# A change to a kernel

A Trainium2 kernel in raw Bass. Each change is traced through the code before it is run; then its result is given, and at the end why.

## The inputs

From the reference program:

~~~python
D_MODEL = 1024
BATCH = 1
SEQ = 512
DEPTH = 1
RET_HEADS = 4
RET_DK = 128
RET_DV = 256
RET_CHUNK = 128
ROPE_BASE = 10000.0
ATT_PATTERNS = ((128, 1), (512, 4), (2048, 16))
ATT_GROUPS = 3
ATT_HEADS_PER_GROUP = 4
ATT_HEADS = ATT_GROUPS * ATT_HEADS_PER_GROUP
ATT_DH = 128
ATT_QBLOCK = 128
REL_BUCKETS = 32
REL_MAX_EXACT = REL_BUCKETS // 2
REL_MAX_DIST = 2048
N_EXPERTS = 32
TOP_K = 4
D_EXPERT = D_MODEL
SWIGLU_LIMIT = 7.0
SWIGLU_ALPHA = 1.702
MOE_BLOCK = 128
EPS = 1e-6
GN_EPS = 1e-5
RET_QK_W = RET_HEADS * RET_DK
RET_V_W = RET_HEADS * RET_DV
ATT_W = ATT_HEADS * ATT_DH
ATT_OUT_W = ATT_HEADS_PER_GROUP * ATT_DH
IN_SPLITS = (RET_QK_W, RET_QK_W, RET_V_W, RET_V_W, ATT_W, ATT_W, ATT_W, D_MODEL, D_MODEL)
IN_W = 9728
MIX_WIDTH = D_MODEL
DA_HEADS = 4
DA_QK_DIM = 64
DA_V_DIM = 2 * DA_QK_DIM
DA_WIDTH = DA_HEADS * DA_V_DIM
GLA_HEADS = 4
GLA_V_DIM = 64
GLA_K_DIM = GLA_V_DIM // 2
GLA_WIDTH = GLA_HEADS * GLA_V_DIM
GLA_GATE_RANK = 16
GLA_GATE_NORM = 16.0
def setup_inputs(seed=0):
    out = dict(first_inputs(seed))
    for name, value in second_inputs(seed + 1).items():
        if name != "x":
            out[name + "_2"] = value
    for name, value in third_inputs(seed + 2).items():
        if name != "x":
            out[name + "_3"] = value
    return out
def setup_inputs(seed=0):
    import zlib
    import numpy as np
    out = dict(_drawn_inputs(seed))
    spreads = {}
    factors = {'b_mlp1': 5.074,
     'b_mlp2': 5.02,
     'rwkv_k_k_3': 6.966,
     'rwkv_ln_w_3': 8.0,
     'rwkv_ln_b_3': 8.0,
     'norm_final_3': 2.692}
    for name, (base, spread) in spreads.items():
        noise = np.random.default_rng([zlib.crc32(name.encode()), seed]).standard_normal(out[name].shape)
        drawn = base * np.exp(spread * noise) if base else spread * noise
        out[name] = jnp.asarray(drawn.astype(out[name].dtype))
    for name, factor in factors.items():
        out[name] = (out[name] * factor).astype(out[name].dtype)
    return out
~~~

## The kernel

This version passes the check below. Parts that the changes do not touch are left out, as marked.

~~~python
import math
from contextlib import ExitStack
from dataclasses import dataclass
from typing import Callable
import numpy as np
import concourse.bass as bass
from concourse import mybir
F32 = mybir.dt.float32
F32R = mybir.dt.float32r
I32 = mybir.dt.int32
ALU = mybir.AluOpType
ACT = mybir.ActivationFunctionType
AX = mybir.AxisListType.X
P = 128
D = 1024
S = 512
# ... lines 17 to 54 left out
class Kit:
    def __init__(self, nc, ctx, A, out, stream):
# ... lines 57 to 61 left out
        self.ones = self.sb(ctx, "ones", [P, P])
        self.ps = ctx.enter_context(nc.psum_tensor("psum", [P, 8, 512], F32))
# ... lines 64 to 75 left out
        self.loads, self.loads_n = self.sem("loads"), 0
# ... lines 77 to 114 left out
    def act_root_table(self, scratch):
        self.act_link(self.nc.scalar.activation(scratch[:, 0:1], self.ones[:, 0:1], ACT.Sqrt))
# ... lines 117 to 146 left out
def linear(K, stage, kind, src, per_unit, act=None, dve=None, act_runs_ahead=2):
# ... lines 148 to 214 left out
        self.K, self.nc = K, K.nc
# ... lines 216 to 261 left out
        K, nc = self.K, self.nc
# ... lines 263 to 303 left out
        K, n, x = self.K, self.first, self.part_of(0)
# ... lines 305 to 313 left out
class SplitWeights(SplitAhead):
    def __init__(self, K, stage, last=None):
# ... lines 316 to 340 left out
    def used(self, ins, place):
# ... lines 342 to 349 left out
    def tiles(self, pe, n, pair, out, count=2):
        nk = self.K.stream.chunks[n][0][3].shape[1]
        for r0, nr, place in self.halves[n]:
            if (n, place) in self.K.multiplied:
                continue
            if n in self.K.split_whole:
# ... lines 356 to 365 left out
                self.used(ins, place)
# ... lines 367 to 374 left out
            self.used(ins, place)
# ... lines 376 to 386 left out
def linear_split(K, stage, kind, src, per_unit, act=None, dve=None, act_runs_ahead=2, paired=True, tiles=None,
# ... lines 388 to 401 left out
    with ExitStack() as ctx:
# ... lines 403 to 488 left out
        def tensor(pe):
            if lead:
                lead.tensor(pe)
            for j in range(units):
# ... lines 493 to 500 left out
                for i in range(j * per, (j + 1) * per):
# ... lines 502 to 514 left out
                    if n in K.split_whole:
# ... lines 516 to 527 left out
                        W.used(ins, place)
# ... lines 529 to 543 left out
                    W.used(ins, place)
# ... lines 545 to 548 left out
        def scalar(sc, follow=None):
# ... lines 550 to 561 left out
        def vector(ve, follow=None):
# ... lines 563 to 603 left out
    def __init__(self, K, name, vectors, ctx, cols=None):
        self.K, self.vectors, self.at, r = K, vectors, {}, 0
# ... lines 606 to 618 left out
        K, r = self.K, self.n
# ... lines 620 to 624 left out
class Norm:
    def __init__(self, K, name, ctx, scale, shift, dst=None, pair=None, xn=None, junk=None):
        self.K, self.nc, self.scale, self.shift, self.dst, self.pair = K, K.nc, scale, shift, dst, pair
        self.name, n_ = name, lambda s: K.sem(f"{name}_{s}")
# ... lines 629 to 648 left out
    def act_tiles(self, sc):
# ... lines 650 to 655 left out
        def root(t):
            sc.wait_ge(self.var, t + 1)
            nc.scalar.activation(self.sd[:, t:t + 1], ss[:, 0, t:t + 1], ACT.Sqrt, scale=1.0 / D).then_inc(self.root, 1)
        def scale(t):
            if t in self.scaled_by_act:
                sc.wait_ge(self.inverted, t + 1)
                nc.scalar.activation(self.xn[:, t, :], x[:, t, :], ACT.Copy, scale=ss[:, 1, t:t + 1])\
                    .then_inc(self.normed_act, 1)
        square(0)
        for t in range(NT):
# ... lines 666 to 668 left out
            if t in (1, 2):
                scale(t - 1)
# ... lines 671 to 734 left out
    def act_scale(self, out, k):
        bias = self.shift[:, k:k + 1] if self.shift is not None else 0.0
        return self.nc.scalar.activation(out, self.K.ps[:, k, :], ACT.Identity, scale=self.scale[:, k:k + 1], bias=bias)
# ... lines 738 to 752 left out
    def dve_evac(self, ve):
# ... lines 754 to 758 left out
        for k in range(KD):
            g = self.scale[:, k:k + 1]
# ... lines 761 to 777 left out
class Modulation:
    def __init__(self, K, stage, ctx, c_cols, bias_cols, bias, gates, mods, gains, vector, sections, chunk, part_banks,
                 total_banks):
        self.K, self.nc, self.c, self.bias_cols, self.bias = K, K.nc, c_cols, bias_cols, bias
        self.gates, self.mods, self.gains, self.sections, self.chunk = gates, mods, gains, sections, chunk
        self.part_banks, self.total_banks = part_banks, total_banks
        n_ = lambda s: K.sem(f"{stage}_{s}")
        self.sig_done, self.cs_done, self.evac, self.loaded = n_("sig"), n_("cs"), n_("evac"), n_("loaded")
# ... lines 786 to 797 left out
    def sp_bias(self, sp):
        for s in self.sections:
            if s in (4, 10):
                sp.dma_start(self.gates[:, s // 6, :], self.bias[s * 512:s * 512 + D].rearrange("(a n) -> a n", a=1)
                             .partition_broadcast(P)).then_inc(self.loaded, 16)
    def act_begin(self, sc):
        self.nc.scalar.activation(self.cv, self.c, ACT.Sigmoid).then_inc(self.sig_done, 1)
    def dve_constants(self, ve):
        K, nc = self.K, self.nc
# ... lines 807 to 819 left out
        K, ahead = self.K, len(self.part_banks)
# ... lines 821 to 842 left out
    def dve_section(self, ve, i):
        K, nc, out, s = self.K, self.nc, self.total(i), self.sections[i]
        sec, half = s // 2, s % 2
        ve.wait_ge(self.summed, i + 1)
        if sec in (2, 5):
            ve.wait_ge(self.loaded, 16 * self.gate_loads)
            gate = self.gates[:, sec // 3, half * 512:(half + 1) * 512]
            nc.vector.tensor_tensor(gate, gate, out, ALU.add).then_inc(self.evac, 1)
# ... lines 851 to 867 left out
def enter(K, C, M, norm, onward):
# ... lines 869 to 871 left out
    with nc.Block() as block:
# ... lines 873 to 913 left out
        def _(ve):
            nc.vector.memset(K.ones[:, :], 1.0)
# ... lines 916 to 927 left out
        self.K, self.nc, self.gain = K, K.nc, gain
        n_ = lambda s: K.sem(f"{name}_{s}")
# ... lines 930 to 972 left out
def leave_and_enter(K, C, key, C3, dst, pair, xg, tile, bias, lam, M):
    nc = K.nc
    n_ = lambda s: K.sem(f"turnover_{s}")
    first, scaled, second, summed, root, inverted = (
        n_(s) for s in ("first", "scaled", "second", "summed", "root", "inverted"))
    with ExitStack() as ctx:
# ... lines 979 to 983 left out
        with nc.Block() as block:
# ... lines 985 to 995 left out
            def _(sc):
# ... lines 997 to 1010 left out
                nc.scalar.activation(sd[:, :, :], sums[:, :, :], ACT.Sqrt, scale=1.0 / D).then_inc(root, 1)
# ... lines 1012 to 1017 left out
                for t in (0, 1):
                    nc.scalar.activation(K.x[:, t, :], xg[:, t, :], ACT.Copy, scale=r[:, 0, t:t + 1])
# ... lines 1020 to 1058 left out
def add_residual(K, stage, src, per_unit, gate=None, norm=None, final=None, guests=(), lead=None, parts=None, loads=None,
                 onward=None, source=None):
    nc = K.nc
    tiles, after = K.sem(f"{stage}_tiles"), norm or final
    gated = K.sem(f"{stage}_gated")
    if norm:
        norm.by_tile(gate is not None)
    def dve(j, banks, wait_tile):
        for t in range(NT):
            wait_tile(t)
            x = K.x[:, t, j * 512:(j + 1) * 512]
            if gate is not None:
                nc.vector.tensor_tensor(banks[:, t, :], banks[:, t, :], gate[:, j * 512:(j + 1) * 512], ALU.mult)\
# ... lines 1072 to 1118 left out
def retention(K, pair, retpair, spare, name, rel, hot, jobs):
# ... lines 1120 to 1126 left out
    with ExitStack() as ctx:
# ... lines 1128 to 1142 left out
        ps = K.ps
        with nc.Block() as block:
# ... lines 1145 to 1154 left out
            def _(pe):
# ... lines 1156 to 1162 left out
                def values(n, bank):
                    for r0, nr, place in W.halves[n]:
# ... lines 1165 to 1168 left out
                        W.used(ins, place)
# ... lines 1170 to 1205 left out
            def _(sc):
# ... lines 1207 to 1211 left out
                for h in range(RH):
# ... lines 1213 to 1232 left out
                    nc.scalar.activation(sg[:, :, :].rearrange("p t n -> p (t n)"),
                                         ps[:, 6:8, :].rearrange("p t n -> p (t n)"), ACT.Sigmoid).then_inc(g_done, 1)
# ... lines 1235 to 1291 left out
def sigmoid_gate(K, stage, pair, dst):
    linear_split(K, stage, "T", pair, 1,
           act=lambda j, banks: K.nc.scalar.activation(dst[:, 2 * j:2 * j + 2, :], banks, ACT.Sigmoid))
class BiasTables:
    def __init__(self, K, name, ctx, rel, hot_dram, jobs, heads, bank, room):
        self.K, self.nc, self.rel, self.hot_dram, self.jobs, self.heads = K, K.nc, rel, hot_dram, jobs, heads
        n_ = lambda s: K.sem(f"{name}_{s}")
# ... lines 1299 to 1301 left out
        self.rows = K.nc.dram_tensor(f"{name}_rows", (heads, self.width), F32, kind="Internal").ap()
# ... lines 1303 to 1336 left out
class Lambda:
    def __init__(self, K, ctx):
        self.K, self.nc, n_ = K, K.nc, lambda s: K.sem(f"b2_lam_{s}")
        self.loaded, self.lsum, self.lexp = n_("loaded"), n_("sum"), n_("exp")
# ... lines 1341 to 1354 left out
        K, nc, gq, lv = self.K, self.nc, self.gq, self.lv
# ... lines 1356 to 1364 left out
        K, nc = self.K, self.nc
# ... lines 1366 to 1368 left out
def dilated(K, pair, attT, T0, T12, M):
# ... lines 1370 to 1375 left out
    scale = float(P) ** -0.5
    ps = K.ps
    with ExitStack() as ctx:
# ... lines 1379 to 1388 left out
        with nc.Block() as block:
# ... lines 1390 to 1467 left out
            def _(sc):
# ... lines 1469 to 1475 left out
                for h in range(AH):
# ... lines 1477 to 1497 left out
                    for c in range(4):
                        u = 4 * h + c
                        sc.wait_ge(maxed, u + 1)
                        nc.scalar.activation(s[:, u % 2, :], s[:, u % 2, :], ACT.Exp, bias=nm[:, u % 2:u % 2 + 1],
                                             scale=1.0, accum_out=l[:, u % 2:u % 2 + 1]).then_inc(softmax, 1)
# ... lines 1503 to 1518 left out
            def _(ve):
                def soften(u):
# ... lines 1521 to 1524 left out
                    nc.vector.scalar_tensor_tensor(s[:, u % 2, 0:S], ps[:, b, :], scale, T0[:, h, 3 - c:3 - c + S],
                                                   ALU.mult, ALU.add).then_inc(biased, 1)
                    nc.vector.scalar_tensor_tensor(s[:, u % 2, S:], ps[:, b + 1, 0:2 * P], scale, T12[:, h, :],
# ... lines 1528 to 1554 left out
class RouteTables:
    def __init__(self, K, ctx, leave, A, gates):
        right = lambda name, shape, dt=F32: ctx.enter_context(K.nc.sbuf_tensor(f"rt_{name}", shape, dt, side="right"))
        self.K, self.A, self.gates = K, A, gates
# ... lines 1559 to 1567 left out
        K, A = self.K, self.A
# ... lines 1569 to 1582 left out
    def act_step(self, sc, j, i):
        nc, raw = self.K.nc, self.b1_raw
        if (j, i) == (1, 2):
            sc.wait_ge(self.K.loads, self.K.loads_n)
            nc.scalar.activation(self.b1_part(0), raw[:, :, 0:256], ACT.Copy).then_inc(self.b1_high, 1)
            nc.scalar.activation(self.b1_part(1), raw[:, :, 256:512], ACT.Identity, scale=1.0,
                                 bias=self.K.ones[:, 0:1]).then_inc(self.b1_high, 1)
        if (j, i) == (1, 3):
            sc.wait_ge(self.b2_gated, 1)
            nc.scalar.activation(self.b2[:, :], self.b2_raw[:, :], ACT.Copy).then_inc(self.b2_high, 1)
    def dve_step(self, ve, j, i):
        K, nc, raw, slots = self.K, self.K.nc, self.b1_raw, self.slots
        if (j, i) == (1, 2):
            ve.wait_ge(K.loads, K.loads_n)
            nc.vector.tensor_tensor(self.b2_raw[:, :], self.b2_raw[:, :], self.gates[0:3 * EXPERTS, :], ALU.mult)\
                .then_inc(self.b2_gated, 1)
            nc.vector.tensor_copy(self.gcol[:, :, 0:2], slots[:, 1:3].unsqueeze(1).to_broadcast([P, NT, 2]))
            nc.vector.tensor_copy(self.slot_base[:, :], slots[:, 0:4])
            nc.vector.tensor_copy(self.eye[:, :], K.ident[:, :])
            nc.vector.tensor_scalar(self.esel[:, :], slots[:, 5:6].to_broadcast([P, CAP]), 0.0, None, ALU.is_equal)
            ve.wait_ge(self.b1_high, 2)
            nc.vector.tensor_tensor(self.b1_part(0)[32:64], raw[32:64, :, 0:256], self.b1_part(0)[32:64].bitcast(F32),
                                    ALU.subtract)
# ... lines 1606 to 1611 stand in the diff
def route(K, R, mix):
    nc = K.nc
    A = K.A
    logit_done, masked, placed = K.sem("rt_logits"), K.sem("rt_masked"), K.sem("rt_placed")
    exp_out, counted = K.sem("rt_expout"), K.sem("rt_counted")
    h_turned, h_copied = K.sem("rt_h_turned"), K.sem("rt_h_copied")
    parts_done, part_copied, sums_made = K.sem("rt_parts"), K.sem("rt_part_copied"), K.sem("rt_sums")
    found_done, listed = K.sem("rt_found"), K.sem("rt_listed")
    unit_e, unit_f, unit_at, unit_last = mix.units
    posm, gate, gsplit, h_rows = mix.posm, mix.gate, mix.gsplit, mix.rows[0]
    X, B, gT, listing = mix.X, mix.B, mix.gT, mix.listing
    split_made, counts_read = K.sem("rt_split_made"), K.sem("rt_counts_read")
    h_bank = lambda t: K.ps[:, 4 + 2 * (t % 2):6 + 2 * (t % 2), :]
    E = EXPERTS
    with ExitStack() as ctx:
        w, b, tri, code, number = R.w, R.b, R.tri, R.code, R.number
        lg = K.sb(ctx, "rt_lg", [P, NT, E])
        m8 = K.sb(ctx, "rt_m8", [P, NT, 8])
        same = K.sb(ctx, "rt_same", [P, NT, E])
        tokens = K.sb(ctx, "rt_tokens", [P, NT, D])
        mask, before = K.sb(ctx, "rt_mask", [P, NT + 2, E]), K.sb(ctx, "rt_before", [P, NT + 1, E])
# ... lines 1633 to 1644 left out
        with nc.Block() as block:
# ... lines 1646 to 1653 left out
            def _(pe):
# ... lines 1655 to 1675 left out
                nc.tensor.matmul(counts, K.ones[:, :], before[:, :, :], start=False, stop=True).then_inc(placed, 1)
# ... lines 1677 to 1689 left out
                nc.tensor.matmul(listing, K.ones[:, :], spread[:, :, :], start=True, stop=True).then_inc(listed, 1)
# ... lines 1691 to 1697 left out
            def _(sc):
# ... lines 1699 to 1703 left out
                for t in range(NT):
                    if t == 2:
                        X.act_first_high(sc, 3)
                        sc.wait_ge(masked, 1)
                        nc.scalar.activation(gate[:, :, :], lg[:, :, :], ACT.Exp).then_inc(exp_out, 1)
# ... lines 1709 to 1716 left out
            def _(ve):
# ... lines 1718 to 1742 left out
                for t in range(NT):
                    K.dve_link(nc.vector.tensor_tensor_scan(cnt[:, :], K.ones[:, 0:E], same[:, t, :],
# ... lines 1745 to 1753 left out
                g = gate[:, :, :]
# ... lines 1755 to 1776 left out
                nc.vector.tensor_tensor_scan(rank[:, :], K.ones[:, 0:E * spans], held[:, :], -1.0, ALU.mult, ALU.add)\
                    .then_inc(counts_read, 1)
                X.dve_stage(ve, 0, True)
                nc.vector.tensor_copy(B["ps_posm"], posm[:, :, :])
                ve.wait_ge(counts_read, 1)
                K.dve_link(nc.vector.scalar_tensor_tensor(hit[:, :], rank[:, :], place[:, 0:1], held[:, :], ALU.is_equal,
                                                          ALU.mult))
                K.dve_link(nc.vector.tensor_tensor(lst[:, :, :], hit[:, :].unsqueeze(1).to_broadcast([P, 2, E * spans]),
                                                   code[:, :, :], ALU.mult))
                K.dve_link(nc.vector.tensor_reduce(found[:, :], lst[:, :, :], AX, ALU.add))
                nc.vector.tensor_tensor(spread[:, :, :], K.ident[:, 0:SPILLS].unsqueeze(1).to_broadcast([P, 2, SPILLS]),
                                        found[:, :].unsqueeze(2).to_broadcast([P, 2, SPILLS]), ALU.mult)\
                    .then_inc(found_done, 1)
                mix.dve_bias(ve, K, 0)
                mix.dve_bias(ve, K, 1)
                ve.wait_ge(listed, 1)
                K.dve_link(nc.vector.tensor_copy(unit_f[:, EXPERTS:EXPERTS + SPILLS], listing[:, 0, :]))
                K.dve_link(nc.vector.tensor_copy(unit_at[:, EXPERTS:EXPERTS + SPILLS], listing[:, 1, :]))
                K.dve_link(nc.vector.tensor_copy(unit_e[:, :], unit_f[:, :]))
                K.dve_link(nc.vector.tensor_scalar(unit_last[:, :], rank[:, E * spans - 1:], float(EXPERTS), None,
                                                   ALU.add))
HALVES = 6
# ... lines 1799 to 1805 stand in the diff
        n_ = lambda s: K.sem(f"moe_{s}")
        self.used, self.high, self.low = n_("used"), n_("high"), n_("low")
        self.picked, self.placed, self.read, self.staged = n_("picked"), n_("placed"), n_("read"), n_("staged")
# ... lines 1809 to 1815 stand in the diff
        self.landed = [n_(f"landed{i}") for i in range(RING)]
        self.y_stored, self.gathering, self.scattering = n_("y_stored"), n_("gathering"), n_("scattering")
        self.first = K.stream.span["moe"][0]
    def ring_slot(self, chunk):
        return (self.first + chunk) % RING
    def raw(self, j):
        return self.K.ring[:, self.ring_slot(j // 2), (j % 2) * HALF:(j % 2 + 1) * HALF]
    def low_of(self, j, n):
        j %= HALVES
        return self.B["low0"][:, j:j + n, :] if j < 2 else self.B["low1"][:, j - 2:j - 2 + n, :]
    def act_high(self, sc, u, j):
        chunk = j // 2
        sc.wait_ge(self.landed[self.ring_slot(chunk)], u * 32 + 16 * (chunk // RING + 1))
        sc.wait_ge(self.used, u * PER + (j - HALVES + 1))
        self.nc.scalar.activation(self.B["high"][:, j % HALVES, :], self.raw(j), ACT.Copy).then_inc(self.high, 1)
    def act_first_high(self, sc, j):
        self.K.wait_chunk(sc, self.first + j // 2)
        self.nc.scalar.activation(self.B["high"][:, j, :], self.raw(j), ACT.Copy).then_inc(self.high, 1)
    def dve_low(self, ve, u, j):
        ve.wait_ge(self.high, u * PER + (j + 2))
# ... lines 1836 to 1839 left out
    def wait_low(self, eng, u, j):
        eng.wait_ge(self.low, u * PER + (j + 1))
    def split(self, part, eng, u, js, ahead):
        for j in js:
            if j < PER:
                part(eng, u, j)
            elif ahead:
                part(eng, u + 1, j - PER)
    def dve_pick(self, ve, v, first=False):
        nc, B = self.nc, self.B
# ... lines 1850 to 1858 left out
    def dve_stage(self, ve, v, first=False):
        nc, B = self.nc, self.B
# ... lines 1861 to 1867 left out
        B = self.B
# ... lines 1869 to 1871 left out
        B = self.B
# ... lines 1873 to 1876 left out
    def dve_y(self, ve, u, m):
        B = self.B
        if m == 0:
            ve.wait_ge(self.scattered, u * 16 + 16)
        ve.wait_ge(self.used, u * PER + (PER - 1 + m))
        self.nc.vector.scalar_tensor_tensor(B["ye"][:, m * 512:(m + 1) * 512], self.K.ps[:, 6 + m, :],
                                            B["gate_u"][:, bass.ds(u, 1)], B["gates_f"][:, m * 512:(m + 1) * 512],
                                            ALU.mult, ALU.mult).then_inc(self.y_ready, 1)
    def dve_unit(self, ve, u, ahead=True):
        nc, B = self.nc, self.B
        def low(*js):
            self.split(self.dve_low, ve, u, js, ahead)
        def low_of_turned(c):
            ve.wait_ge(self.aT_high, u * 4 + (c + 1))
            out = B["aT"][:, :, 2 * c:2 * c + 2, :]
            nc.vector.tensor_tensor(out[:, 1, :, :].rearrange("p a b -> p (a b)"), self.K.ps[:, 3, 0:256],
                                    out[:, 0, :, :].rearrange("p a b -> p (a b)").bitcast(F32), ALU.subtract)\
                .then_inc(self.aT, 1)
        def clamp(c):
            ve.wait_ge(self.used, u * PER + (4 * c + 4))
# ... lines 1897 to 1908 stand in the diff
        low(8)
        multiply(0)
        if ahead:
            self.dve_stage(ve, u + 1)
        low(10)
        clamp(1)
        low(12)
        multiply(1)
        low_of_turned(0)
        low(14)
        clamp(2)
        low(16)
        multiply(2)
        low_of_turned(1)
        low(18)
        clamp(3)
        low(20)
        multiply(3)
        low_of_turned(2)
# ... lines 1928 to 1957 left out
        self.nc.gpsimd.tensor_copy(self.B["target"][:, :], self.B["rows"][:, :]).then_inc(self.aimed, 1)
    def pool_scatter(self, po, u):
        po.wait_ge(self.aimed, u + 2)
        po.wait_ge(self.y_ready, u * 2 + 4)
        po.sem_inc(self.scattering, 1)
        self.nc.gpsimd.indirect_dma_start(self.B["y_rows"],
                                          bass.IndirectOffsetOnAxis(ap=self.B["target"][:, 0:1], axis=0),
                                          self.B["ye"][:, :], None, compute_op=ALU.add).then_inc(self.scattered, 16)
    def pool_unit(self, po, u, ahead=True):
        self.pool_keep(po, u)
        if ahead:
            self.pool_gather(po, u + 1)
        self.pool_aim(po, u)
        self.pool_scatter(po, u)
    def act_xe(self, sc, v):
        sc.wait_ge(self.x_turned, v + 1)
        self.nc.scalar.activation(self.B["xe"][:, 0, :, :].rearrange("p k n -> p (k n)"),
                                  self.K.ps[:, 4:6, :].rearrange("p a n -> p (a n)"), ACT.Copy).then_inc(self.xe_high, 1)
    def act_unit(self, sc, u, ahead=True):
# ... lines 1977 to 2002 stand in the diff
        if ahead:
            self.act_xe(sc, u + 1)
        high(25, 26, 27, 28, 29)
    def pe_place(self, pe, v, first=False):
        nc, B = self.nc, self.B
        out = B["ps_place"]
        pe.wait_ge(self.picked, v + 1)
        if not first:
            pe.wait_ge(self.staged, v)
        nc.tensor.matmul(out, B["eye"][:, :], B["slot_base"][:, :], start=True, stop=False)
        for t in range(NT):
            ins = nc.tensor.matmul(out, B["pick"][:, t, :], B["gcol"][:, t, :], start=False, stop=(t == NT - 1))
        ins.then_inc(self.placed, 1)
    def pe_x_turn(self, pe, v):
        pe.wait_ge(self.gathered, v * 16 + 16)
        for k in range(KD):
            ins = self.nc.tensor.transpose(self.K.ps[:, 4 + k // 4, (k % 4) * P:(k % 4 + 1) * P],
                                           self.B["xg"][:, k * P:(k + 1) * P], self.K.ident[:, :])
        ins.then_inc(self.x_turned, 1)
    def pe_unit(self, pe, u, ahead=True):
        nc, ps, B = self.nc, self.K.ps, self.B
        def turn(c):
            pe.wait_ge(self.act_done, u * 4 + (c + 5))
# ... lines 2026 to 2030 left out
        def product(out, lhs, j, k0, started):
            pe.wait_ge(self.high, u * PER + (j + 1))
# ... lines 2033 to 2041 left out
            ins.then_inc(self.used, 1)
        pe.wait_ge(self.xe, u + 1)
        pe.wait_ge(self.esel, u + 1)
        for c in range(4):
            pe.wait_ge(self.act_done, u * 4 + (c + 3))
# ... lines 2047 to 2059 left out
            product(ps[:, 6 + m, :], B["aT"], j, 2 * k, False)
            if j == 17 and ahead:
                self.pe_x_turn(pe, u + 1)
            if j == 18:
                turn(3)
def expert_source(A, e, chunk):
    return A["w_experts"][bass.ds(e, 1), chunk].rearrange("e p n -> p (e n)")
class Mixture:
    def __init__(self, K, ctx, R, units, rows, gates_f):
        sb = lambda name, shape, dt=F32: K.sb(ctx, f"moe_{name}", shape, dt)
        lane = lambda i: K.hT[:, i, :].rearrange("p (b n) -> p b n", b=2)
        self.units, self.rows = units, rows
        self.posm, self.gate = sb("posm", [P, NT, EXPERTS]), sb("gate", [P, NT, EXPERTS])
        self.gsplit, self.gT = sb("gsplit", [P, NT, 3, EXPERTS], F32R), sb("gT", [3 * EXPERTS, S], F32R)
        unit_e, unit_f, unit_at, _ = units
        table = K.ps[:, 2, :]
        self.listing = table[:, 400:400 + 2 * SPILLS].rearrange("p (i s) -> p i s", i=2)
        B = {"ps_posm": table[:, 0:NT * EXPERTS].rearrange("p (t e) -> p t e", e=EXPERTS),
             "ps_gate": table[:, 128:384].rearrange("p (t s e) -> p t s e", s=2, e=EXPERTS),
# ... lines 2079 to 2085 stand in the diff
             "rows": sb("rows", [P, 1], I32), "target": sb("target", [P, 1], I32), "xg": sb("xg", [P, D]),
             "xe": sb("xe", [P, 2, KD, CAP], F32R),
             "aT": sb("aT", [P, 2, KD, CAP], F32R), "ye": sb("ye", [P, D]),
             "high": sb("high", [P, HALVES, HALF], F32R), "low0": sb("low0", [P, 2, HALF], F32R)}
        self.B, self.X = B, Experts(K, B)
        self.bias_done, self.y_started = K.sem("moe_bias_done"), K.sem("moe_y_started")
        self.gate_turned, self.gate_copied = K.sem("moe_gate_turned"), K.sem("moe_gate_copied")
        self.bias = lambda t: K.ps[:, (4, 0, 6, 0)[t]:(4, 0, 6, 0)[t] + 2, :]
    def dve_bias(self, ve, K, t):
        ve.wait_ge(self.bias_done, t + 1)
        x = K.x[:, t, :]
        K.nc.vector.tensor_tensor(x, self.bias(t).rearrange("p a n -> p (a n)"), x, ALU.add).then_inc(self.y_started, 1)
    def pe_bias(self, K, R, t):
        for m in range(2):
            ins = K.nc.tensor.matmul(self.bias(t)[:, m, :], self.gT[:, t * P:(t + 1) * P],
                                     R.b2[:, m * 512:(m + 1) * 512], start=True, stop=True)
        ins.then_inc(self.bias_done, 1)
def mixture(K, mix):
    nc, A, ring = K.nc, K.A, K.stream
# ... lines 2105 to 2107 left out
    assert last - first == RING and 12 % RING == 0 and PER % HALVES == 0 and PER % 6 == 0
    after, B, X, y_started, y_complete = SplitAhead(K, last), mix.B, mix.X, mix.y_started, K.sem("moe_y_complete")
    with ExitStack() as ctx:
        B["low1"] = K.sb(ctx, "moe_low1", [P, HALVES - 2, HALF], F32R)
        with nc.Block() as block:
# ... lines 2113 to 2144 left out
            def _(ve):
                n1 = ve.value_load(unit_last[0:1, 0:1], min_val=EXPERTS - 1, max_val=EXPERTS + SPILLS - 1)
                ve.nop().then_inc(X.act_done, 4)
# ... lines 2148 to 2190 left out
def block1(K):
    nc, A = K.nc, K.A
    with ExitStack() as ctx:
        gates = K.sb(ctx, "b1_gates", [P, 2, D])
# ... lines 2195 to 2199 left out
        common = (col("c", KD), col("bias0", 4 * KD), A["b_ada"][0], gates, mods, (col("g_mix", KD), col("g_ffn", KD)),
                  cv[:, :])
        routing = ctx.enter_context(ExitStack())
        with nc.sbuf_tensor("b1_merged", [P, KD, S], F32) as merged:
# ... lines 2204 to 2240 left out
            with ExitStack() as leave:
                tables = RouteTables(K, routing, leave, A, gates[:, 1, :])
                add_residual(K, "w_o", merged, 2, gate=gates[:, 0, :],
                             norm=Norm(K, "b1_norm2", leave, mods[:, 2, :], mods[:, 3, :], K.hT), loads=tables, source=source)
            kept.close()
        with ExitStack() as mctx:
# ... lines 2247 to 2249 left out
            rows = [nc.dram_tensor(f"moe_{s}_rows", (ROWS, D), F32, kind="Internal").ap() for s in ("h", "y")]
            mix = Mixture(K, mctx, tables, units, rows, gates[:, 1, :])
# ... lines 2252 to 2294 left out
DH, DQK, DV = 4, 64, 128
GH, GDK, GDV, GC = 4, 32, 64, 64
C2_Q, C2_K, C2_V = 0, 512, 1024
C2_GQK, C2_GV, C2_GLR, C2_GR, C2_POOL = 1536, 1792, 2048, 2064, 2320
LAM_INIT = 0.8 - 0.6 * math.exp(0.0)
# ... lines 2300 to 2321 left out
def group_norm(K, name, view, groups, width, eps, centre=False):
# ... lines 2323 to 2346 left out
def turn_tiles(K, name, sources, dests, scale=None):
    nc = K.nc
    turned, copied = K.sem(f"{name}_turned"), K.sem(f"{name}_copied")
    with nc.Block() as block:
# ... lines 2351 to 2359 left out
        def _(sc):
            for i, dst in enumerate(dests):
                sc.wait_ge(turned, i + 1)
                s = scale(i) if scale else None
                nc.scalar.activation(dst, K.ps[:, i % 8, :], ACT.Identity, scale=s if s is not None else 1.0, bias=0.0)\
                    .then_inc(copied, 1)
def diff_attention(K, name, qT, kT, v, TB, neg_lam, a_out, ss, M, G):
    nc, ps = K.nc, K.ps
# ... lines 2368 to 2372 left out
    with ExitStack() as ctx:
# ... lines 2374 to 2381 left out
        with nc.Block() as block:
# ... lines 2383 to 2429 left out
            def _(sc):
                def soften(u):
                    b, n = u % 2, (u % NT + 1) * P
                    sc.wait_ge(maxed, u + 1)
                    for m in range(2):
                        nc.scalar.activation(s[:, b, m, 0:n], s[:, b, m, 0:n], ACT.Exp, bias=nm[:, b, m:m + 1],
                                             scale=1.0, accum_out=l[:, b, m:m + 1]).then_inc(softmax, 1)
# ... lines 2437 to 2489 left out
        self.K = K
# ... lines 2491 to 2497 left out
        K, A = self.K, self.K.A
# ... lines 2499 to 2508 left out
def rest_projections(K, pair, rest, glrT, qk, qkT, gq):
    nc, ps = K.nc, K.ps
# ... lines 2511 to 2515 left out
    with ExitStack() as ctx:
# ... lines 2517 to 2521 left out
        with nc.Block() as block:
# ... lines 2523 to 2529 left out
            def _(pe):
                for j in range(4):
                    if j >= 2:
                        pe.wait_ge(K.act_evac, act0 + j - 1)
                    for r0, nr, place in W.halves[first + j]:
# ... lines 2535 to 2538 left out
                        W.used(ins, place)
# ... lines 2540 to 2553 left out
            def _(sc):
# ... lines 2555 to 2569 left out
                for i in range(2 * DH):
                    sc.wait_ge(turned, i + 1)
                    nc.scalar.activation(qkT[:, i // DH, i % DH, :], ps[:, turn_bank[i], :], ACT.Identity,
                                         scale=gq if i < DH else 1.0, bias=0.0).then_inc(copied, 1)
# ... lines 2574 to 2591 left out
def mixture_tail(K, G, glrT, qk, rest, ss, pool_scale, mixedT):
    nc, ps = K.nc, K.ps
    zdone, absd, ln_in, lndone, la_ready, cum, after_ready, expd, decd, qk_ready, turned, qkT_ready, scored, masked = (
        K.sem(f"gla_{n}") for n in "z abs ln_in ln la cum after exp dec qk turned qkT scored masked".split())
# ... lines 2596 to 2604 left out
    with ExitStack() as ctx:
# ... lines 2606 to 2612 left out
        gate = K.sb(ctx, "gla_gate", [P, NT, GH * GDV])
# ... lines 2614 to 2620 left out
        with nc.Block() as block:
# ... lines 2622 to 2717 left out
            def _(sc):
                sc.wait_ge(absd, 1)
                nc.scalar.activation(flat(az), flat(az), ACT.Exp, scale=-1.0).then_inc(ln_in, 1)
# ... lines 2721 to 2726 left out
                nc.scalar.activation(flat(en), ps[:, 1, :], ACT.Exp, scale=-1.0).then_inc(expd, 1)
# ... lines 2728 to 2732 left out
                for i in range(2):
                    nc.scalar.activation(mixedT[:, 6 + i, :], ps[:, 6 + i, :], ACT.Identity, scale=pool_scale[:, i:i + 1],
# ... lines 2735 to 2738 left out
                nc.scalar.activation(flat(gate), flat(gr), ACT.Sigmoid).then_inc(gated, 1)
                for i in range(DH):
                    sc.wait_ge(a_turned, i + 1)
                    nc.scalar.activation(mixedT[:, i, :], ps[:, 4 + i, :], ACT.Identity, scale=G.sg[:, :], bias=0.0)
# ... lines 2743 to 2751 left out
                nc.scalar.activation(mixedT[:, 4, :], ps[:, 0, :], ACT.Copy, scale=G.gn[:, 0:1])
            @block.vector
            def _(ve):
# ... lines 2755 to 2798 left out
                K.dve_link(nc.vector.tensor_tensor(flat(gate), flat(gate), flat(gr), ALU.mult))
                def gated_half(half):
                    nc.vector.tensor_tensor(rows_of(b_out, half), ps[:, 2 + half, :], rows_of(gate, half), ALU.mult)\
# ... lines 2802 to 2820 left out
def swiglu_up(K, stage, ctx, pair, ffT):
    nc = K.nc
    sg = K.sb(ctx, f"{stage}_sig", [P, 2, 2, S])
    def act(j, banks):
        return nc.scalar.activation(sg[:, j % 2, :, :], banks[:, 0:2, :], ACT.Sigmoid)
# ... lines 2826 to 2831 left out
class Later:
    def __init__(self, K, ctx):
# ... lines 2834 to 2841 left out
        self.gates = K.sb(ctx, "b3_gates", [P, 2, D])
# ... lines 2843 to 2845 left out
def block2(K):
    nc, A = K.nc, K.A
    with ExitStack() as ctx:
        K.later = Later(K, K.later_ctx)
# ... lines 2850 to 2852 left out
        C3, gates3, mods3 = K.later.cols, K.later.gates, K.later.mods
# ... lines 2854 to 2902 left out
HD = 64
# ... lines 2904 to 2906 left out
RW_T = 4
RW_H = 8
CT = P // RWKV_C
DECAY_SCALE = -math.exp(-0.5)
# ... lines 2911 to 2925 left out
class Prepare:
    def __init__(self, K, ctx, keep, feat, col):
        self.K, self.nc, self.feat, self.col = K, K.nc, feat, col
        n_ = lambda s: K.sem(f"rp_{s}")
        self.loaded, self.padded, self.folded, self.tanhd, self.turned, self.vcopied, self.squared = (
            n_(s) for s in ("loaded", "padded", "folded", "tanh", "turned", "vcopied", "squared"))
        self.summed, self.clamped, self.root, self.inverse, self.spread, self.unit = (
            n_(s) for s in ("summed", "clamped", "root", "inverse", "spread", "unit"))
# ... lines 2934 to 2973 left out
    def pe_w(self, pe, w2):
        pe.wait_ge(self.tanhd, 1)
        pe.wait_ge(self.widened, 32)
        for c in range(RW_T):
            if c == 3:
                pe.wait_ge(self.clamped, 1)
# ... lines 2980 to 2999 left out
    def act_begin(self, sc):
        nc = self.nc
        nc.scalar.activation(self.feat[0:64, 12, :], self.feat[0:64, 12, :], ACT.Tanh).then_inc(self.tanhd, 1)
        for c in range(RW_T):
            nc.scalar.activation(self.beta[:, c, :], self.k[:, c, :], ACT.Square, scale=self.one("k_k", c))\
# ... lines 3005 to 3007 left out
    def act_root(self, sc):
        sc.wait_ge(self.clamped, 1)
        self.nc.scalar.activation(self.rn, self.rn, ACT.Sqrt).then_inc(self.root, 1)
    def act_sigmoids(self, sc):
        nc = self.nc
        nc.scalar.activation(self.sgT[:, :], self.feat[:, 13, :], ACT.Sigmoid)
        for c in range(RW_T):
            sc.wait_ge(self.w_done, c + 1)
            nc.scalar.activation(self.ld[:, c, :], self.bank(c), ACT.Sigmoid, bias=self.one("w0", c)).then_inc(self.w_sig, 1)
        for c in range(RW_T):
            sc.wait_ge(self.a_done, c + 1)
            nc.scalar.activation(self.a[:, c, :], self.bank(c), ACT.Sigmoid, bias=self.one("a0", c)).then_inc(self.a_sig, 1)
    def act_scale(self, sc, c):
        self.nc.scalar.activation(self.beta[:, c, :], self.a[:, c, :], ACT.Identity, scale=self.one("k_a", c),
                                  bias=self.omk[:, c:c + 1]).then_inc(self.scaled, 1)
    def act_exps(self, sc, c):
        sc.wait_ge(self.scanned, c + 1)
        self.nc.scalar.activation(self.ld[:, c, :], self.a[:, c, :], ACT.Exp, scale=DECAY_SCALE).then_inc(self.grown, 1)
        sc.wait_ge(self.grown, c + 1)
        self.nc.scalar.activation(self.a[:, c, :], self.a[:, c, :], ACT.Exp, scale=-DECAY_SCALE).then_inc(self.shrunk, 1)
    def dve_begin(self, ve):
        K, nc = self.K, self.nc
        nc.vector.memset(self.hsel[:, 2:32], 0.0).then_inc(self.padded, 1)
        nc.vector.tensor_scalar(self.omk[:, :], self.col("k_a", RW_T), -1.0, 1.0, ALU.mult, ALU.add)
    def dve_clamp(self, ve):
        ve.wait_ge(self.summed, 1)
        self.nc.vector.tensor_scalar(self.rn, self.K.ps[:, 4, :], 1e-24, None, ALU.max).then_inc(self.clamped, 1)
# ... lines 3035 to 3073 left out
def forget_sums(K, fcols, neg_f, R):
    nc, ps, A = K.nc, K.ps, K.A
    absd, expd, lnd, spread, summed, loaded = (K.sem(f"ff_{n}") for n in "abs exp ln spread sum loaded".split())
    with ExitStack() as ctx:
# ... lines 3078 to 3082 left out
        with nc.Block() as block:
# ... lines 3084 to 3109 left out
            def _(sc):
                R.act_begin(sc)
                sc.wait_ge(absd, 1)
                nc.scalar.activation(az[:, :, :], az[:, :, :], ACT.Exp, scale=-1.0).then_inc(expd, 1)
# ... lines 3114 to 3118 left out
            def _(pe):
# ... lines 3120 to 3124 left out
                for h in range(4):
                    for s in range(NT):
                        for t in range(s + 1):
                            ins = nc.tensor.matmul(ps[:, h, s * P:(s + 1) * P], lfb[:, t, h, :],
                                                   tri[:, :] if t == s else K.ones[:, :], start=(t == 0), stop=(t == s))
# ... lines 3130 to 3132 left out
def causal_attention(K, qkT, v, neg_f, y, R):
    nc, ps, A = K.nc, K.ps, K.A
    scores, biased, diag, maxed, softmax, turned, pT_ready, av, stored = (
        K.sem(f"ca_{n}") for n in "scores biased diag maxed softmax turned pT av stored".split())
    U, PLAIN = 4 * NT, 2 * NT
    with ExitStack() as ctx:
# ... lines 3139 to 3144 left out
        with nc.Block() as block:
# ... lines 3146 to 3193 left out
            def _(sc):
                def soften(u):
                    n, b = (u % NT + 1) * P, u % 2
                    sc.wait_ge(maxed, u + 1)
                    for m in range(2):
                        src, scale = (s[:, b, m, 0:n], 1.0) if u < PLAIN else (ps[:, 2 * b + m, 0:n], float(HD) ** -0.5)
                        nc.scalar.activation(s[:, b, m, 0:n], src, ACT.Exp, bias=nm[:, b, m:m + 1],
                                             scale=scale, accum_out=l[:, u % 4, m:m + 1]).then_inc(softmax, 1)
# ... lines 3202 to 3283 left out
    nc, ps, A = K.nc, K.ps, K.A
    n_ = lambda s: K.sem(f"rs_{s}")
    ba_done, ka_done, turned, ba_read, ka_read, t_new, off_ready, xd, x_ready, tx = (
        n_(s) for s in "ba ka turned baread karead tnew off x xready tx".split())
    filled, taken, ud, at_ready, un_ready, corr_done, rt_ready, g_done, g_ready, ch, s_ready, yd, y_ready = (
        n_(s) for s in "fill taken u at un corr rt g gready chain state y yready".split())
# ... lines 3290 to 3565 left out
def rwkv_finish(K, y, ya, R, col, out, source):
    nc, ps, A = K.nc, K.ps, K.A
    n_ = lambda s: K.sem(f"rf_{s}")
    loaded, ya_turned, ya_copied, v_turned, v_ready, gate_done = (
        n_(s) for s in ("loaded", "yaturned", "yacopied", "vturned", "vready", "gate"))
    centred, squared, var, root, normed, y_turned, scaled = (
        n_(s) for s in ("centred", "squared", "var", "root", "normed", "yturned", "scaled"))
# ... lines 3573 to 3575 left out
    with ExitStack() as ctx:
        g2 = K.sb(ctx, "rf_g2", [P, 512])
        sq = K.sb(ctx, "rf_sq", [P, NT, 512])
        vT, gate = (K.sb(ctx, f"rf_{s}", [P, RW_T, S]) for s in ("vT", "gate"))
# ... lines 3580 to 3582 left out
        with nc.Block() as block:
# ... lines 3584 to 3617 left out
            def _(sc):
# ... lines 3619 to 3632 left out
                for c in range(RW_T):
# ... lines 3634 to 3638 left out
                    nc.scalar.activation(vT[:, c, :], ps[:, c, :], ACT.Identity, scale=1.0, bias=lb[:, c:c + 1])\
                        .then_inc(v_ready, 1)
                for c in range(RW_T):
                    sc.wait_ge(gate_done, c + 1)
                    nc.scalar.activation(gate[:, c, :], ps[:, 4 + c, :], ACT.Copy).then_inc(gate_copied, 1)
# ... lines 3644 to 3649 left out
            def _(ve):
# ... lines 3651 to 3671 left out
                for c in range(RW_T):
# ... lines 3673 to 3676 left out
                    nc.vector.tensor_tensor(out[:, 2 + c, :], gate[:, c, :], out[:, 2 + c, :], ALU.mult)\
# ... lines 3678 to 3680 left out
def conv_up(K, stage, ctx, pair, cw, ffT):
# ... lines 3682 to 3684 left out
    copied, conv, sig, made = (K.sem(f"cu_{n}") for n in "copied conv sig made".split())
# ... lines 3686 to 3699 left out
    def scalar(sc, follow):
        for j in range(units + 1):
# ... lines 3702 to 3704 left out
            for i in range(4):
# ... lines 3706 to 3716 left out
                if j and i == 3:
# ... lines 3718 to 3720 left out
                    nc.scalar.activation(sg, c[:, 0:2, :], ACT.Sigmoid).then_inc(sig, 1)
    def vector(ve, follow):
        K.dve_link(nc.vector.memset(u[:, :, :, 0:2], 0.0))
        for j in range(units):
# ... lines 3725 to 3747 left out
            ve.wait_ge(sig, j + 1)
# ... lines 3749 to 3753 left out
def block3(K):
    nc, A = K.nc, K.A
    with ExitStack() as ctx:
        gates, mods, col = K.later.gates, K.later.mods, K.later.col
# ... lines 3758 to 3784 left out
        with ffn:
            taps = (Columns(K, "b3_cw01", [("0", A["conv_w_3"][0, 0]), ("1", A["conv_w_3"][0, 1])], ffn),
                    Columns(K, "b3_cw2b", [("2", A["conv_w_3"][0, 2]), ("b", A["conv_b_3"][0])], ffn))
            with ExitStack() as leave:
                norm = Norm(K, "b3_norm2", leave, mods[:, 2, :], mods[:, 3, :], K.hT, pair)
                add_residual(K, "b3_out", K.hT, 2, gate=gates[:, 0, :], norm=norm, guests=taps,
# ... lines 3791 to 3794 left out
            add_residual(K, "b3_down", ffT, 6, gate=gates[:, 1, :],
                         final=Final(K, "b3_final", ffn, A["norm_final_3"], ya), lead=up, parts=parts_in(pair))
def t5_bucket(dist, max_dist):
    exact = 16
    d = np.maximum(dist, 1).astype(np.float32)
    large = exact + (np.log(d / np.float32(exact)) / np.float32(math.log(max_dist / exact)) * np.float32(16))\
# ... lines 3801 to 3808 left out
def shape_constants():
# ... lines 3810 to 3822 left out
    c["k_decay"] = np.stack([np.where(dist >= 0, np.exp(np.maximum(dist, 0) * g), 0.0) * RDK ** -0.5 for g in log_g],
# ... lines 3824 to 3849 left out
        before = ((f + P - p) < win) / np.float32(win)
# ... lines 3851 to 3877 left out
        K = Kit(nc, ctx, A, out, stream)
# ... lines 3879 to 3908 left out
~~~

## The check

Each version is built for the chip and then run in the instruction-level simulator with its race detector on. The run must end, and the outputs must be finite and agree with the reference within bounds. A version can fail by a data race, a semaphore race, a deadlock, NaN or inf, wrong values, a read of memory that it has not written, or a refusal by the build. The simulator fills memory that was never written with NaN and refuses most reads of bytes that still belong to an earlier tile.

## Change 1, to the kernel above

~~~diff
--- before.py
+++ after.py
@@ -1606,6 +1606,7 @@
             nc.vector.scalar_tensor_tensor(self.b1_part(1)[32:64], raw[32:64, :, 256:512], 1.0,
                                            self.b1_part(1)[32:64].bitcast(F32), ALU.add, ALU.subtract)
         if (j, i) == (2, 0):
+            nc.vector.tensor_scalar(self.gates, self.gates, 1.0 / ALPHA, None, ALU.mult)
             ve.wait_ge(self.b2_high, 1)
             nc.vector.tensor_tensor(self.b2[64:96, :], self.b2_raw[64:96, :], self.b2[64:96, :].bitcast(F32),
                                     ALU.subtract)
@@ -1799,7 +1800,7 @@
 PER = 2 * 12
 ROWS = S + P
 LIMIT, ALPHA = 7.0, 1.702
-SIG_LIMIT = 1.0 / (1.0 + math.exp(-ALPHA * LIMIT))
+GLU_LIMIT = ALPHA * LIMIT / (1.0 + math.exp(-ALPHA * LIMIT))
 class Experts:
     def __init__(self, K, bufs):
         self.K, self.nc, self.B = K, K.nc, bufs
@@ -1809,7 +1810,7 @@
         self.esel = n_("esel")
         self.gathered, self.scattered = K.moe_gathered, K.moe_scattered
         self.x_turned, self.xe_high, self.xe = n_("x_turned"), n_("xe_high"), n_("xe")
-        self.clamped, self.sig, self.act_done = n_("clamped"), n_("sig"), n_("act_done")
+        self.clamped, self.glu, self.act_done = n_("clamped"), n_("glu"), n_("act_done")
         self.kept, self.aimed, self.retired = n_("kept"), n_("aimed"), n_("retired")
         self.a_turned, self.aT_high, self.aT = n_("a_turned"), n_("aT_high"), n_("aT")
         self.y_ready = n_("y_ready")
@@ -1897,12 +1898,9 @@
             nc.vector.tensor_scalar(B["lin"][:, c % 2, :], self.K.ps[:, c % 2, 256:512], 1.0 + LIMIT, 1.0 - LIMIT,
                                     ALU.min, ALU.max).then_inc(self.clamped, 1)
         def multiply(c):
-            ve.wait_ge(self.sig, u * 4 + (c + 1))
-            ve.wait_ge(self.clamped, u * 8 + (2 * c + 1))
-            nc.vector.scalar_tensor_tensor(B["glu"][:, c % 2, :], B["sig"][:, c % 2, :], SIG_LIMIT, B["lin"][:, c % 2, :],
-                                           ALU.min, ALU.mult).then_inc(self.clamped, 1)
-            ve.wait_ge(self.clamped, u * 8 + (2 * c + 2))
-            nc.vector.scalar_tensor_tensor(B["a"][:, c % 2, :], self.K.ps[:, c % 2, 0:256], LIMIT, B["glu"][:, c % 2, :],
+            ve.wait_ge(self.glu, u * 4 + (c + 1))
+            ve.wait_ge(self.clamped, u * 4 + (c + 1))
+            nc.vector.scalar_tensor_tensor(B["a"][:, c % 2, :], B["glu"][:, c % 2, :], GLU_LIMIT, B["lin"][:, c % 2, :],
                                            ALU.min, ALU.mult).then_inc(self.act_done, 1)
         low(6)
         clamp(0)
@@ -1977,26 +1975,26 @@
         nc, B = self.nc, self.B
         def high(*js):
             self.split(self.act_high, sc, u, js, ahead)
-        def sigmoid(c):
-            sc.wait_ge(self.clamped, u * 8 + (2 * c + 1))
+        def gate(c):
+            sc.wait_ge(self.used, u * PER + (4 * c + 4))
             sc.wait_ge(self.act_done, u * 4 + (c + 3))
-            nc.scalar.activation(B["sig"][:, c % 2, :], self.K.ps[:, c % 2, 0:256], ACT.Sigmoid, scale=ALPHA)\
-                .then_inc(self.sig, 1)
+            nc.scalar.activation(B["glu"][:, c % 2, :], self.K.ps[:, c % 2, 0:256], ACT.Silu, scale=ALPHA)\
+                .then_inc(self.glu, 1)
         def turned(c):
             sc.wait_ge(self.a_turned, u * 4 + (c + 5))
             nc.scalar.activation(B["aT"][:, 0, 2 * c:2 * c + 2, :].rearrange("p a b -> p (a b)"),
                                  self.K.ps[:, 3, 0:256], ACT.Copy).then_inc(self.aT_high, 1)
-        nc.scalar.activation(B["unused"], self.K.ones[:, 0:1], ACT.Sigmoid)
+        nc.scalar.activation(B["unused"], self.K.ones[:, 0:1], ACT.Silu)
         high(6, 7, 8, 9)
-        sigmoid(0)
+        gate(0)
         high(10, 11, 12, 13)
-        sigmoid(1)
+        gate(1)
         turned(0)
         high(14, 15, 16, 17)
-        sigmoid(2)
+        gate(2)
         turned(1)
         high(18, 19, 20, 21)
-        sigmoid(3)
+        gate(3)
         turned(2)
         high(22, 23, 24)
         turned(3)
@@ -2079,7 +2077,7 @@
              "ps_row": table[:, 384:385], "ps_place": table[:, 388:392], "from_end": R.from_end[:, :],
              "unit_e": unit_e, "unit_f": unit_f, "unit_at": unit_at, "gates_f": gates_f,
              "h_rows": rows[0], "y_rows": rows[1], "iota": R.iota[:, :],
-             "sig": lane(4), "glu": lane(5), "lin": lane(6), "a": lane(7),
+             "glu": lane(5), "lin": lane(6), "a": lane(7),
              "b1": R.b1, "eye": R.eye, "slot_base": R.slot_base, "unused": R.slots[:, 7:8],
              "gate_u": sb("gate_u", [P, EXPERTS + SPILLS + 1]), "gcol": R.gcol,
              "pick": sb("pick", [P, NT, CAP], F32R), "esel": R.esel, "source": sb("source", [P, 1], I32),
~~~

### Trace

1. The diff, hunk by hunk.
 - `dve_step` at (2, 0): adds an in-place VectorE `tensor_scalar` on `self.gates` ([P, D], SBUF), with no semaphore.
 - Constant: `SIG_LIMIT` becomes `GLU_LIMIT = ALPHA * LIMIT / (1 + exp(-ALPHA * LIMIT))`.
 - `Experts.__init__`: semaphore `sig` becomes `glu`.
 - `multiply(c)`: two VectorE instructions become one. The PSUM read goes away, one `clamped` increment goes away, and the thresholds become `u * 4 + (c + 1)`.
 - `act_unit`: `sigmoid` becomes `gate`. It waits on `used` instead of `clamped`, computes `Silu` from bank `c % 2` columns 0:256, and writes `B["glu"]`. The warming activation also becomes `Silu`.
 - `Mixture`: the key `sig` (lane 4) is dropped; `glu` stays on lane 5.

2. Scaling of the gates. Is the unscaled gate still used where it must be? `dve_step` (1, 2) multiplies `b2_raw` by `self.gates[0:3 * EXPERTS, :]`, and (2, 0) follows it on the same queue. VectorE is strict FIFO, and the in-place write comes a whole step after the read. The b2 product therefore keeps the full gate, which is right because the bias is not multiplied by ALPHA. The later printed reader is `dve_y`, through `gates_f`, which is `gates[:, 1, :]`, the same memory given to `RouteTables`. Between them stand the end of the `add_residual` work, the route block and many VectorE instructions. The Trainium skill (the VectorE page) warns that a same-engine read-after-write can be stale, but one intervening VectorE instruction removes that in its measurement, and here there are very many. The operand is fp32 SBUF in and out with immediate scalars, which is legal. `ALPHA` stands lower in the module but is resolved when the method runs.

3. Arithmetic. Old: `min(sigmoid(1.702 x), SIG_LIMIT) * lin * min(x, 7)`. New: `min(silu(1.702 x), GLU_LIMIT) * lin`, where silu(z) = z sigmoid(z).
 For x > 7, z exceeds 11.914 and silu is increasing there, so the minimum gives 11.914 sigmoid(11.914), the constant. For 0 < x < 7 it gives 1.702 x sigmoid. For x < 0 silu is negative and the minimum does nothing, as before.
 The surplus factor 1.702 meets `1.0 / ALPHA` in `dve_y`. The product through w2 is linear, and the b2 bias is added separately through `pe_bias`, so values agree up to rounding and table error.

4. Counts on `clamped`. `clamp(c)` has one printed increment. The old `multiply` added a second, hence 8 per unit. With that gone, a unit adds 4.
 Unit 0: `multiply(0)` waits for 1, `multiply(3)` for 4. Unit 1: `multiply(0)` waits for 5. A middle unit 10: `multiply(2)` waits for 43, reached by its own `clamp(2)`. No printed wait keeps a multiple of 8; `sigmoid` held the other and was replaced.
 `glu` gains 4 per unit: `gate(0)` of unit 0 makes 1, `gate(3)` makes 4, matching `u * 4 + (c + 1)`.

5. Can this deadlock? `gate(c)` waits `used >= u * 24 + 4c + 4`, from PE, and `act_done >= u * 4 + c + 3`. With the initial `ve.nop().then_inc(X.act_done, 4)`, unit 0 needs 3, 4, 5, 6. The first two are met at once; `gate(2)` needs `multiply(0)` and `gate(3)` needs `multiply(1)`. On VectorE, `multiply(0)` is queued before `clamp(2)` and needs only `gate(0)` and `clamp(0)`. ScalarE's removed wait on `clamped` only loosens the graph, so no cycle is formed.

6. Reuse of buffers. `glu[:, 0]` is written by `gate(2)`; its earlier reader `multiply(0)` is covered by `act_done >= 5`. Across units, `gate(0)` of unit 1 waits for 7, which includes unit 0's `multiply(2)`, the last reader of slot 0.
 `lin[:, 0]` is rewritten by `clamp(2)`, queued after `multiply(0)` and behind `used` 12. PE starts group c only after `act_done >= u * 4 + c + 3`, which for c = 2 is `multiply(0)`.
 Does that still cover both readers of the PSUM bank before PE overwrites it? `multiply` waits on both `glu` and `clamped`, so its `act_done` follows both reads. This closes.

7. The bank shared by `gate` and `clamp`. The old `sigmoid(c)` waited `clamped >= u * 8 + 2c + 1`, so VectorE's read of columns 256:512 finished before ScalarE read columns 0:256. No data needed that wait; it kept the two reads of one bank apart. Is there any other order now?
 `clamp(c)`: `ve.wait_ge(self.used, u * PER + (4 * c + 4))`, then reads `ps[:, c % 2, 256:512]`.
 `gate(c)`: `sc.wait_ge(self.used, u * PER + (4 * c + 4))`, then reads `ps[:, c % 2, 0:256]`.
 At u = 0, c = 0 both are released by `used` reaching 4, and both read bank 0 on all 128 partitions.

8. Could an indirect chain order them? On VectorE `clamp(0)` stands after `low(6)`, which needs `high` 8. ScalarE issues `high(6, 7, 8, 9)` before `gate(0)`, and none of these needs `clamp(0)`. In the other direction, `clamp(0)` needs nothing made after `gate(0)`. Both `act_done` thresholds were met at the start.
 A middle trip, c = 1: `clamp(1)` follows `multiply(0)` and `low(10)`, so it needs `high` 12, from `high(11)`. `gate(1)` follows `high(13)`, which waits `used` 8, the same PE event. `used` 8 needs products up to j = 7, whose low halves come from `low(6)`, before `clamp(0)`. Nothing links `clamp(1)` to `gate(1)`.
 Last trip, c = 3: both wait `used` 16. Products 12 to 15 need lows up to `low(14)`, queued before `clamp(2)`. `gate(3)` also needs `multiply(1)`, which precedes `clamp(2)` and so also `clamp(3)`. The pair is unordered again.

9. Does a read against a read matter? The Trainium skill's PSUM page says that ScalarE and VectorE accesses to one bank and 32-partition quadrant at the same time raise `PSUM_COLLISION`, reads against reads included, and at disjoint columns. The separate column halves 0:256 and 256:512 therefore do not help. Ordering by a semaphore is required, and the diff removed it.

10. Remaining places. `Silu` is named among the functions on the ScalarE page; an fp32 PSUM source with an SBUF destination is legal. `glu` is written by `gate` before `multiply` reads it. No printed line still uses `B["sig"]` or `self.sig`; some lines of the class are left out. The transposes' bank 3 keeps its order through `aT_high`.

11. Weighing. Arithmetic, counts, buffer reuse and progress all hold. The one fault is in step 7: two engines read the same bank after the same `used` value with nothing between them, in every unit and for every c. The forecast is a PSUM bank conflict. The doubt left is whether the check reports a conflict of two reads.

Verdict before the run: it fails with a data race (chance of passing: 30 in 100).

### Result

The version failed with a data race.

~~~text
RaceCondition: Single-core race (core 0)
WRITE(b1_gates) without proper synchronization with prior op READ(b1_gates) which is DVE instruction #275, but this WRITE is only synchronized with DVE instructions through #274.
Prior Instruction I-5462 : DVE TensorTensor wait:S[loads]>=320 out=[dt.float32@rt_b2_raw_set:[[1024, 96], [1, 1024]]] in=[dt.float32@rt_b2_raw_set:[[1024, 96], [1, 1024]], dt.float32@b1_gates_set+1024:[[2048, 96], [1, 1024]]] op=AluOpType.mult  update:S[rt_b2_gated]++1
Current Instruction I-5470 : DVE TensorScalarPtr out=[dt.float32@b1_gates_set+1024:[[2048, 128], [1, 1024]]] in=[dt.float32@b1_gates_set+1024:[[2048, 128], [1, 1024]], 0.5875440658049353] op0=AluOpType.mult reverse0=False op1=AluOpType.bypass reverse1=False apply_transpose=False is_tensor_scalar_addr=False is_scalar_tensor_tensor=False is_tensor_tensor_scan=False negate_second_output=False 
~~~

## Trying a fix

READ(b1_gates) is I-5462, DVE #275: `dve_step` at (1, 2) multiplies `b2_raw` by `self.gates` and increments `rt_b2_gated`. I-5470, the line added at (2, 0), overwrites those gates in place while synchronized only through #274. Queue order alone does not order this read and write; step 2 took it as enough. The `b1_high` wait covers ScalarE copies that do not depend on #275, and `b2_high` is awaited only after the write. The repair must observe #275 before writing: its own semaphore, at count 1, says exactly that.

The change dropped a second order, found in step 7: `gate(c)` and `clamp(c)` read one PSUM bank after the same `used` value. Waiting for `clamped` at `u * 4 + (c + 1)` restores it.

~~~diff
--- before.py
+++ after.py
@@ -1607,4 +1607,5 @@
                                            self.b1_part(1)[32:64].bitcast(F32), ALU.add, ALU.subtract)
         if (j, i) == (2, 0):
+            ve.wait_ge(self.b2_gated, 1)
             nc.vector.tensor_scalar(self.gates, self.gates, 1.0 / ALPHA, None, ALU.mult)
             ve.wait_ge(self.b2_high, 1)
@@ -1977,5 +1978,5 @@
             self.split(self.act_high, sc, u, js, ahead)
         def gate(c):
-            sc.wait_ge(self.used, u * PER + (4 * c + 4))
+            sc.wait_ge(self.clamped, u * 4 + (c + 1))
             sc.wait_ge(self.act_done, u * 4 + (c + 3))
             nc.scalar.activation(B["glu"][:, c % 2, :], self.K.ps[:, c % 2, 0:256], ACT.Silu, scale=ALPHA)\
~~~

The first wait names the very increment of #275, already queued, so it cannot block. The second uses one `clamped` increment per `clamp(c)`: 1 to 4 in unit 0, 5 to 8 in unit 1. `clamp(c)` needs nothing from `gate(c)`, and `clamp(c + 1)` follows `multiply(c)`, which waits for `gate(c)`, so neither a cycle nor an early increment arises. No space changes. Hidden risks are the simulator's `Silu` and rounding against the bounds. Chance of passing: 84 in 100.

The patched version passed the check.

The run confirms that the race is gone and that the new `clamped` counts end with correct values; the patched version was not run on a chip. The `b2_gated` wait cures the reported fault with the exact increment needed. The second hunk puts `gate(c)` behind `clamp(c)` again, as the original had it; the `used` count is still covered, because `clamp(c)` waits for it. No run tested either hunk alone, so neither the bank fault nor its cure is proven.

## Why change 1 failed

The deciding rule comes from the message: queue order alone does not order a VectorE write behind an earlier VectorE read of the same bytes for this checker. The original kernel had no such write; in its printed lines this half of the gates is only read from `dve_step` on.

Likely only the checker objects to the missing wait: the Trainium skill gives VectorE a strict FIFO, and six printed VectorE instructions stand between. It measures stale read-after-write without a semaphore, which is another hazard than this write-after-read. On a chip the `b2_gated` wait therefore likely only makes explicit an order that already held.

The trace in hindsight. The verdict was right by a wrong cause: steps 7 to 9 blamed two reads of one PSUM bank. Step 2 held the real pair and dismissed it: "VectorE is strict FIFO, and the in-place write comes a whole step after the read" is no order for the checker. Step 11's "The one fault is in step 7" is false for the same reason, and its "buffer reuse" holds for the buffers of step 6 but not for the gates buffer. The runs do not settle the bank fault, since the failing run stopped at the earlier race and the patched version orders those reads; the rule that step 9 quotes for a chip stands. The counts in steps 4 to 8 recount correctly; step 8 leans on partly left-out PE lines.

To carry over. When a VectorE write is added over bytes that VectorE reads earlier through a different access pattern (here 96 partitions against 128), find the semaphore wait or explicit drain ahead of it that proves each earlier VectorE read of those bytes complete, through another engine's chain if need be, since this checker does not accept queue order.
